# A change to a kernel

A Trainium2 kernel in Tile. Each change is traced through the code before it is run; then its result is given, and at the end why.

## The inputs

From the reference program:

~~~python
D_MODEL = 1024
BATCH = 1
SEQ = 512
DEPTH = 2
DEEPNORM_ALPHA = (2 * DEPTH) ** 0.25
DEEPNORM_BETA = (8 * DEPTH) ** -0.25
LN_EPS = 1e-5
ROPE_THETA = 500000.0
ROPE_FRACTION = 4
RWKV_HEAD_DIM = 64
RWKV_DIM = D_MODEL // 2
RWKV_HEADS = RWKV_DIM // RWKV_HEAD_DIM
DECAY_LORA = max(32, int(round(1.8 * D_MODEL ** 0.5 / 32)) * 32)
ICLR_LORA = max(32, int(round(1.8 * D_MODEL ** 0.5 / 32)) * 32)
GATE_LORA = max(32, int(round(0.6 * D_MODEL ** 0.8 / 32)) * 32)
RWKV_GN_EPS = 64e-5
RWKV_PROJ_COLS = 3 * RWKV_DIM + DECAY_LORA + ICLR_LORA + GATE_LORA
MOBA_HEAD_DIM = 128
MOBA_WIDTH = D_MODEL - RWKV_DIM
MOBA_HEADS = MOBA_WIDTH // MOBA_HEAD_DIM
MOBA_BLOCK = 256
MOBA_TOPK = 3
MOBA_Q_CHUNK = 16
AB_IN_COLS = RWKV_PROJ_COLS + 3 * MOBA_WIDTH
AB_OUT_COLS = RWKV_DIM + MOBA_WIDTH
DIL_PAIRS = ((128, 1), (512, 4), (2048, 16))
DIL_GROUPS = len(DIL_PAIRS)
DIL_HEAD_DIM = 128
DIL_HEADS = D_MODEL // DIL_HEAD_DIM
C_WIDTH = DIL_HEADS * DIL_HEAD_DIM
def setup_inputs(seed=0):
    out = dict(first_inputs(seed))
    for name, value in second_inputs(seed + 1).items():
        if name != "x":
            out[name + "_2"] = value
    return out
def setup_inputs(seed=0):
    import zlib
    import numpy as np
    out = dict(_drawn_inputs(seed))
    spreads = {}
    factors = {'ab_w_up': 8.0,
     'ab_a0': 6.435,
     'ab_k_k': 156.455,
     'ab_k_a': 8.0,
     'ab_lnx_g': 8.0,
     'ab_lnx_b': 8.0,
     's5_lambda_re_2': 200.0,
     'mix_gain_2': 3.59,
     'ln_mix_post_2': 3.131,
     'ln_ffn_pre_2': 3.376,
     'ln_ffn_post_2': 48.163,
     's5_lambda_im_2': 24.221,
     's5_b_re_2': 33.704,
     's5_b_im_2': 34.184,
     's5_c_re_2': 34.68,
     's5_c_im_2': 33.864,
     's5_log_dt_2': 24.345}
    for name, (base, spread) in spreads.items():
        noise = np.random.default_rng([zlib.crc32(name.encode()), seed]).standard_normal(out[name].shape)
        drawn = base * np.exp(spread * noise) if base else spread * noise
        out[name] = jnp.asarray(drawn.astype(out[name].dtype))
    for name, factor in factors.items():
        out[name] = (out[name] * factor).astype(out[name].dtype)
    return out
~~~

## The kernel

This version passes the check below. Parts that the changes do not touch are left out, as marked.

~~~python
import math
import numpy as np
import concourse.bass as bass
import concourse.tile as tile
from concourse import mybir
from contextlib import ExitStack
F32 = mybir.dt.float32
F32R = mybir.dt.float32r
BF16 = mybir.dt.bfloat16
I32 = mybir.dt.int32
AF = mybir.ActivationFunctionType
ALU = mybir.AluOpType
AX = mybir.AxisListType
PSUM = bass.MemoryType.PSUM
P = 128
T = 512
NT = 4
D = 1024
ALPHA = 4.0 ** 0.25
NEG = -1e30
BY_HALVES_W = 6
BY_HALVES_M = 4
# ... lines 23 to 28 stand in the diff
RACE_DIL = (0.5, 0.1, 1.0)
RACE_B = (0.5, 0.1, 1.0)
def bc(ap, n):
    return ap.unsqueeze(len(ap.shape)).to_broadcast(list(ap.shape) + [n])
def make_consts():
    packs = {}
    def add(pack, name, a):
# ... lines 36 to 38 left out
        packs.setdefault(pack, []).append((name, full))
    i = np.arange(P)
    p_, c_ = i[:, None], i[None, :]
    c32 = np.arange(32)[None, :]
    same64 = (p_ // 64) == (c_ // 64)
    add("all", "ident", np.eye(P))
    add("all", "i32", (p_ % 32) == c32)
    a = p_ % 32
    for h in (1, 2, 4, 8, 16):
        add("all", f"lev{h}", (a // (2 * h) == c32 // (2 * h)) & ((a // h) % 2 == 0) & ((c32 // h) % 2 == 1))
    add("all", "hsel", np.stack([i < 64, i >= 64], 1))
    add("all", "rst64", np.broadcast_to((np.arange(T) % 64 != 0)[None, :], (P, T)))
    add("all", "caus", np.where(c_ > p_, NEG, 0.0))
# ... lines 52 to 69 left out
    add("b2", "caust", np.where(p_ > c_, NEG, 0.0))
# ... lines 71 to 80 left out
    for pk, items in packs.items():
        at = 0
        for name, a in items:
            where[name] = (pk, at, at + a.shape[1])
            at += a.shape[1]
# ... lines 86 to 88 left out
class Kern:
    def __init__(self, tc, ctx, consts):
# ... lines 91 to 93 left out
        self.gemm = None
        self.psG = ctx.enter_context(tc.tile_pool(name="psG", bufs=2, space=PSUM))
# ... lines 96 to 112 left out
    def c(self, name):
        pack, a, b = CCOL[name]
        return self.ct[pack][:, a:b]
    def mps(self, name):
        return self.psM.tile([P, 512], F32, name=name, tag="ps")
# ... lines 118 to 131 left out
    def rsqrt1(self, pool, x, scale, eps, tag):
# ... lines 133 to 135 left out
        if scale is None:
            nc.vector.tensor_scalar(m, x[:, 0:1], x[:, 1:2], eps, op0=ALU.add, op1=ALU.add)
        else:
            nc.vector.tensor_scalar(m, x, scale, eps, op0=ALU.mult, op1=ALU.add)
# ... lines 140 to 146 left out
    def wpools(self, ctx, raws, his, los, side="left", free=False):
        n = self.wn = self.wn + 1
        def pool(name, bufs):
            return ctx.enter_context(self.tc.tile_pool(name=f"{name}{n}", bufs=bufs, side=side))
        def ring(r, pools, bufs):
            e = [pools, [-1 if free else self.turn] * bufs]
            r.append(e)
# ... lines 154 to 158 left out
    def take(self, ring):
        self.turn += 1
        e = min(ring, key=lambda e: min(e[1]))
        e[1].remove(min(e[1]))
        e[1].append(self.turn)
        return e[0]
    def wfetch(self, w, ci, unit=None, cap=8):
# ... lines 166 to 170 left out
        for k in range(0, kt, step) if unit is None else [unit * step]:
            m = min(step, kt - k)
            pr = self.take(self.wr)
            raw = pr.tile([P, self.WE], F32, name="wr", tag="wr")[:, 0 : m * n]
            self.nc.sync.dma_start(out=raw.rearrange("p (k n) -> p k n", k=m), in_=src[:, k : k + m, :])
            out.append((raw, m, n))
        return out
    def wsplit(self, fetched, pool=False):
        nc = self.nc
        out = []
        for raw, m, n in fetched:
            ph, pl = self.take(self.wp)
            hi = ph.tile([P, self.WE], F32R, name="wh", tag="wh")[:, 0 : m * n]
            lo = pl.tile([P, self.WE], F32R, name="wl", tag="wl")[:, 0 : m * n]
            nc.scalar.copy(hi, raw)
            eng = nc.gpsimd if pool else nc.vector
            eng.tensor_tensor(lo, raw, hi.bitcast(F32), op=ALU.subtract)
            out += [(hi[:, j * n : j * n + n], lo[:, j * n : j * n + n]) for j in range(m)]
        return out
    def wload(self, w, ci, pool=False):
        return self.wsplit(self.wfetch(w, ci), pool)
    def split(self, hi, lo, src):
        self.nc.scalar.copy(hi, src)
        self.nc.vector.tensor_tensor(lo, src, hi.bitcast(F32), op=ALU.subtract)
    def gemm_w(self, ps, w, c0, m, x, t0=0, tn=T, start=True, stop=True):
        nc = self.nc
        n = len(w)
        xh, xl = x
        for k, (h, l) in enumerate(w):
            hs, ls = h[:, c0 : c0 + m], l[:, c0 : c0 + m]
            a, b = xh[:, k, t0 : t0 + tn], xl[:, k, t0 : t0 + tn]
# ... lines 202 to 216 stand in the diff
            nxt = None
            ps = self.psG.tile([P, 512], F32, name="gemm", tag="g")
            n = len(w)
            for k, (h, l) in enumerate(w):
                nc.tensor.matmul(ps[0:m], lhsT=h[:, 0:m], rhs=xh[:, k, :], start=k == 0, stop=False)
# ... lines 222 to 235 stand in the diff
        self.po = [p.tile([P, 512], F32, name="pjps", tag="g" if p is self.psG else "ps") for p in pools]
        units = list(dict.fromkeys(k // 2 for k in order))
        wk, nxt = {}, self.wfetch(w, 0, units.pop(0))
        for n, k in enumerate(order):
            if k // 2 not in wk:
                wk[k // 2] = self.wsplit(nxt)
                nxt = self.wfetch(w, 0, units.pop(0)) if units else None
# ... lines 243 to 246 left out
            for t, ps in enumerate(self.po):
# ... lines 248 to 250 left out
    def race(self, chains, over, keep, hop, ls):
        t, owed, ready, waits, waited, stuck = 0.0, 0.0, [0.0] * len(chains), set(), set(), 0
        while any(chains):
            ready += [t] * (len(chains) - len(ready))
            live = [i for i, c in enumerate(chains) if c and i not in waits]
            i = min(live, key=lambda j: ready[j]) if live else None
            if self.gemm is not None and (i is None or ready[i] > t or owed > 0.6):
                r = next(self.gemm, None)
                if r is None:
                    self.gemm = over()
# ... lines 261 to 279 left out
            else:
# ... lines 281 to 283 left out
                at = max(t, ready[i]) if r[0] else ready[i]
                if r[0]:
                    t = at + r[0]
                    owed += keep * r[0]
                ready[i] = at + max(r[0], ls * r[1]) + hop
        while self.gemm is not None:
            if next(self.gemm, None) is None:
                self.gemm = over()
    def gemm_x(self, ps, x, t0, w, c0=0, n=512, start=True, stop=True):
# ... lines 293 to 295 left out
        for k, (h, l) in enumerate(w):
# ... lines 297 to 300 left out
def pack_chunks(w, chunks):
    out, spec, off = [], [], 0
    for r0, kt, c0, n in chunks:
        out.append(w[r0 : r0 + kt * P, c0 : c0 + n].reshape(kt, P, n).transpose(1, 0, 2).ravel())
        spec.append((off, kt, n))
        off += P * kt * n
    return np.ascontiguousarray(np.concatenate(out)), spec
def rwkv_order():
    o = list(range(1536, 1664))
    for p in range(4):
        s = slice(p * 128, p * 128 + 128)
# ... lines 312 to 324 left out
def rwkv(K, ctx, x, win, first, par_d, wup_d, gup_d, yT, heads, done, load, more):
# ... lines 326 to 328 left out
    sp = ctx.enter_context(tc.tile_pool(name="rw1", bufs=1))
    s2 = ctx.enter_context(tc.tile_pool(name="rw2", bufs=2))
# ... lines 331 to 351 left out
    def mixed(R, name, mt, m=P, pool=None):
        def evac(ps):
            z = (pool or s2).tile([P, T], F32, name=name)
            nc.scalar.activation(z[0:m], ps[0:m], AF.Copy, scale=omm[0:m, mt : mt + 1])
            nc.vector.scalar_tensor_tensor(
                z[0:m, 1:T], ps[0:m, 0 : T - 1], par[0:m, mt : mt + 1], z[0:m, 1:T], op0=ALU.mult, op1=ALU.add
            )
            R[name] = z
        return mt, m, evac
    def tmaj(src):
        ps = K.mps("ptm")
# ... lines 363 to 365 left out
    def gate(R):
        for j, m in ((0, P), (1, 32)):
# ... lines 368 to 371 left out
            nc.scalar.activation(z, z, AF.Tanh, scale=0.5)
            nc.vector.tensor_scalar(z, z, 0.5, 0.5, op0=ALU.mult, op1=ALU.add)
            yield 0, 0.6
    def prep(p, R):
# ... lines 376 to 378 left out
        cs = slice(p * P, p * P + P)
        pw = K.mps("pw")
# ... lines 381 to 384 left out
        nc.scalar.activation(ld, pw, AF.Tanh, scale=0.5, bias=hw0[:, p : p + 1])
        pa = K.mps("pa")
        nc.tensor.matmul(pa, lhsT=wup[64:128, cs], rhs=wa[64:128, :], start=True, stop=True)
        yield 0.85, 0.85
        nc.scalar.activation(tha, pa, AF.Tanh, scale=0.5, bias=ha0[:, p : p + 1])
# ... lines 390 to 394 left out
        mid = s2.tile([P, 8], F32, name="mid")
# ... lines 396 to 400 left out
        nc.vector.tensor_tensor(cum, cum, bc(mid, 64), op=ALU.subtract)
# ... lines 402 to 404 left out
        nc.scalar.activation(e2, cumf, AF.Exp, scale=-1.0)
# ... lines 406 to 417 left out
        nc.scalar.activation(sq, zk, AF.Square, scale=pc("k_k", p))
# ... lines 419 to 447 left out
        R.update(at=at_, bt=bt, kt=kt, rt=rt, wc=wc, bk=bk, kk=kk_tm, v=v_tm)
# ... lines 449 to 452 left out
        ps = tmaj(R["at"])
# ... lines 454 to 476 left out
    def core(p, R, Z):
# ... lines 478 to 482 left out
        for h in range(2):
# ... lines 484 to 495 left out
            pv = ps[:, 0:256].rearrange("p (w t c) -> p w t c", w=2, t=NT)
# ... lines 497 to 500 left out
        nc.vector.tensor_tensor(xc, xc, cn("i32").unsqueeze(1).to_broadcast([P, 8, 32]), op=ALU.add)
# ... lines 502 to 504 left out
        for lev in (2, 4, 8, 16, 32):
# ... lines 506 to 547 left out
        both = [(s, s // 4, s % 4, c, slice(64 * c, 64 * c + 64)) for s in range(8) for c in range(2)]
# ... lines 549 to 598 left out
        pi = K.mps("py").rearrange("p (s v) -> p s v", s=8)
# ... lines 600 to 642 left out
        s1 = s2.tile([P, 8], F32, name="gs1")
# ... lines 644 to 648 left out
        nc.vector.tensor_tensor(ykf, ykf, bc(s1, 64), op=ALU.subtract)
# ... lines 650 to 659 left out
        nc.vector.tensor_tensor(ykf, ykf, bc(rs, 64), op=ALU.mult)
# ... lines 661 to 666 left out
        nc.scalar.activation(yo, pyt, AF.Identity, scale=pc("lg", p), bias=pc("lb", p))
# ... lines 668 to 683 left out
    tasks = [mixed(wa_, "rwa", 0, P, sp)]
# ... lines 685 to 691 left out
    K.gemm = K.stream(win, tasks, x, first)
# ... lines 693 to 715 left out
def moba(K, ctx, c0, rope_d, yT, done):
    nc, tc = K.nc, K.tc
    sp = ctx.enter_context(tc.tile_pool(name="mo1", bufs=1))
    s2 = ctx.enter_context(tc.tile_pool(name="mo2", bufs=2))
# ... lines 720 to 722 left out
    scale = 128**-0.5
    over = [False] * 4
    def product(R, h, j):
        n = ("mq", "mk", "mvt")[j]
        def evac(ps):
            R[n] = s2.tile([P, T], F32, name=n)
            nc.scalar.copy(R[n], ps)
        return c0 + 3 * h + j, P, evac, lambda: h < 2 or over[h - 2]
    def head(h, R):
# ... lines 732 to 746 left out
        pv = K.mps("mopv")
# ... lines 748 to 784 left out
    res = []
    for h in range(4):
        R = {}
        res.append(([product(R, h, j) for j in range(3)], head(h, R)))
    return res, lambda: nc.sync.dma_start(out=rope, in_=rope_d.rearrange("p (w t) -> p w t", w=2))
class Stream:
    def __init__(self, K, ctx):
        self.K = K
        self.p = ctx.enter_context(K.tc.tile_pool(name="res", bufs=1))
        self.sm = ctx.enter_context(K.tc.tile_pool(name="ressm", bufs=2))
        self.x = self.p.tile([P, NT, D], F32, name="xres")
        self.sums = self.p.tile([P, NT, 3], F32, name="sums")
# ... lines 797 to 803 left out
        self.region.enter_context(self.K.tc.manual_schedule(engines={self.K.nc.vector.engine}))
# ... lines 805 to 823 left out
        K, nc = self.K, self.K.nc
# ... lines 825 to 837 left out
    def transposed(self, t, act, src=None):
        K, nc = self.K, self.K.nc
        src = self.x[:, t, :] if src is None else src
        for h in range(2):
# ... lines 842 to 847 left out
            pv = ps.rearrange("p (k t) -> p k t", k=4)
# ... lines 849 to 852 left out
        self.K.nc.scalar.activation(junk, src, AF.Square, scale=D**-0.5, accum_out=ss[:, c : c + 1])
    def pre_norm(self, pool, t, g, act):
        K, nc = self.K, self.K.nc
# ... lines 856 to 873 left out
        K, nc = self.K, self.K.nc
# ... lines 875 to 885 left out
    def residual(self, t, c, ps, f=ALPHA):
        xs = self.x[:, t, 512 * c : 512 * c + 512]
        self.K.nc.vector.scalar_tensor_tensor(xs, xs, f, ps, op0=ALU.mult, op1=ALU.add, accum_out=self.sums[:, t, c : c + 1])
# ... lines 889 to 894 left out
        K = self.K
# ... lines 896 to 900 left out
    def mlp(self, pool, act, tiles, hidden, w2, sink, done, fuse, ordered=False):
        K, nc = self.K, self.K.nc
# ... lines 903 to 933 left out
    def sq_relu_mlp(self, pool, act, w1, w2, done, nf, fuse, between=None):
        K, nc = self.K, self.K.nc
        first = {}
        def hidden(m):
# ... lines 938 to 940 left out
            if m == 0:
                for i in range(nf):
                    first[i] = K.mps("mlp0") if i < 4 else K.psG.tile([P, 512], F32, name="mlp0", tag="g")
# ... lines 944 to 959 left out
    def swiglu(self, pool, act, w1, w2, acc, whole, done):
        K, nc = self.K, self.K.nc
        first = []
        def hidden(m):
            if m == 0:
                for i in range(BY_HALVES_W):
                    n = ("ffg", "ffu")[i % 2]
                    first.append(K.mps(n) if i < 4 else K.psG.tile([P, 512], F32, name=n, tag="g"))
# ... lines 968 to 989 left out
class Halves:
    def __init__(self, K, yT):
        self.K, self.y, self.ys, self.ready, self.have = K, yT, None, [], set()
# ... lines 993 to 997 left out
    def done(self, i):
        if self.ys is None:
            self.ready.append(i)
# ... lines 1001 to 1006 left out
class Lane:
    def __init__(self, K, ctx, n, side, banks=2):
        self.K, self.side = K, side
        self.p = ctx.enter_context(K.tc.tile_pool(name=f"ps{n}", bufs=banks, space=PSUM))
        self.a = ctx.enter_context(K.tc.tile_pool(name=f"pa{n}", bufs=1, space=PSUM))
    def ps(self, name):
        return self.p.tile([P, 512], F32, name=name, tag="ps")
    def acc(self, name):
        return self.a.tile([P, 512], F32, name=name, tag="pa")
    def pool(self, ctx, name, bufs=1):
        return ctx.enter_context(self.K.tc.tile_pool(name=name, bufs=bufs, side=self.side))
# ... lines 1018 to 1023 left out
def dilated(K, ctx, S, x, win, rope_d, yT, ys, w_out):
    nc, tc = K.nc, K.tc
    K.constants(ctx, "dil")
    sp = ctx.enter_context(tc.tile_pool(name="di1", bufs=1))
    s2 = ctx.enter_context(tc.tile_pool(name="di2", bufs=2))
# ... lines 1029 to 1032 left out
    scale = 128**-0.5
    R, at = {}, [0]
    def evac(h, j):
        def f(ps):
            z = s2.tile([P, T], F32, name=f"dz{j}")
            nc.scalar.copy(z.rearrange("p (t r i) -> p t r i", t=NT, r=4), ps.rearrange("p (t i r) -> p t r i", t=NT, r=4))
            if j < 4:
                sh = s2.tile([32, T], F32, name="dsh")
                nc.vector.stream_shuffle(sh, z[0:32], swap)
                nc.gpsimd.tensor_tensor(sh, sh, rope[:, 1, :], op=ALU.mult)
                nc.vector.tensor_tensor(z[0:32], z[0:32], rope[:, 0, :], op=ALU.mult)
                nc.gpsimd.tensor_tensor(z[0:32], z[0:32], sh, op=ALU.add)
            R[h, j] = z
        return f
    def head(h, L):
# ... lines 1048 to 1052 left out
        pv = L.ps("dipv")
        for t in range(NT):
            nc.tensor.transpose(pv[:, t * P : t * P + P], vt[:, t * P : t * P + P], ident)
        yield 0.45, 0.6
        nc.scalar.copy(v.rearrange("p t d -> p (t d)"), pv)
# ... lines 1058 to 1071 left out
        ps = score(0)
        yield 0.7, 0.8
        for t in range(NT):
# ... lines 1075 to 1079 left out
            nc.vector.tensor_tensor_reduce(
                s_[:, 0:w], ps[:, 0:w], K.c(f"dil{t}"), scale=scale, scalar=-3e38, op0=ALU.add, op1=ALU.max, accum_out=st[:, 0:1]
# ... lines 1082 to 1085 left out
            nc.scalar.activation(s_[:, 0:w], s_[:, 0:w], AF.Exp, bias=st[:, 1:2], accum_out=st[:, 2:3])
# ... lines 1087 to 1092 left out
            nc.vector.tensor_tensor(
                e.rearrange("p (b r i) -> p b r i", r=4, i=32),
                s_[:, n0 : n0 + n].rearrange("p (b i) -> p b i", i=32).unsqueeze(2).to_broadcast([P, t + 1, 4, 32]),
                cl.unsqueeze(1).unsqueeze(3).to_broadcast([P, t + 1, 4, 32]), op=ALU.mult,
# ... lines 1097 to 1108 left out
            nc.scalar.copy(pT[:, h0 : 4 * n], pt[:, h0 : 4 * n])
# ... lines 1110 to 1113 left out
        nc.scalar.copy(yT[:, h, :].rearrange("p (t i r) -> p t r i", t=NT, r=4), po.rearrange("p (t r i) -> p t r i", t=NT, r=4))
        at[0] = h + 1
# ... lines 1116 to 1119 left out
    first = {j: K.mps("dips") for j in js[:4]}
    S.halves([(ps, K.wload(win, j), P) for j, ps in first.items()], x)
    for j in js[:4]:
        evac(0, j)(first[j])
    K.shared(False)
    with ExitStack() as c:
        L = Lane(K, c, "D", "left", 3)
        pp = c.enter_context(tc.tile_pool(name="psP", bufs=2, space=PSUM))
        tasks = [(5 * h + j, P, evac(h, j), lambda h=h: at[0] > h - 2) for h in range(8) for j in js]
        K.gemm = K.stream(win, tasks[4:], x)
        more = [K.early(w_out, ys, have, lambda: True, [K.psG, K.psG, pp, pp])]
        K.race([[head(h, L) for h in range(8)]], lambda: more.pop() if more else None, *RACE_DIL)
        wk = K.wload(w_out, 1)
        for t, ps in enumerate(K.po):
# ... lines 1134 to 1136 left out
W2 = {n: 128 * i for i, n in enumerate(
    "u0 u1 hq0 hq1 hf0 hf1 hi0 hi1 hg0 hg1 fq0 fq1 fk0 fk1 fv0 fv1 mq0 mq1 mk0 mk1 mv0 mv1 mo0 mo1".split())}
W2I = {n: i for i, n in enumerate(list(W2) + ["gates"])}
# ... lines 1140 to 1151 left out
    for j in range(3):
        r[32 * j : 32 * j + 4, 28] = gb[4 * j : 4 * j + 4]
    return r
class Block2:
    def __init__(self, K, ctx, S, x, win, par_d, yT):
# ... lines 1157 to 1163 stand in the diff
        self.sp = ctx.enter_context(K.tc.tile_pool(name="b2", bufs=1))
# ... lines 1165 to 1175 stand in the diff
        nc.gpsimd.memset(self.ones, 1.0)
        self.fneg = self.sp.tile([4, T], F32, name="fneg")
        self.negM = self.sp.tile([4, T], F32, name="mnM")
        self.bm = self.sp.tile([P, NT, 2, 4], F32, name="mbm")
    def pc(self, n, i=0):
        a = PAR2[n][0] + i
        return self.par[:, a : a + 1]
    def run(self, s5prep, glu_d, w_out, ctx_ps, act_ys):
        K = self.K
        A, B = Lane(K, ctx_ps, "A", "left"), Lane(K, ctx_ps, "B", "right")
# ... lines 1186 to 1192 stand in the diff
                return None
            self.Y.start(act_ys())
            return K.early(w_out, self.Y.ys, self.Y.have, lambda: self.Y.poll() and not chains[0], [K.psG, K.psG, A.p, A.p])
        K.race(chains, over, *RACE_B)
    def evac(self, n):
        R, nc, j = self.R, self.nc, int(n[2])
        def f(ps):
            o = R[n[0]]
            if n[0:2] in ("hi", "fv", "mv"):
                z = o.tile([P, T], F32, name="valt", tag="valt", bufs=2)
                nc.scalar.copy(z, ps)
            elif n[0:2] in ("hf", "hq"):
                z = o.tile([P, T], F32, name=n[0:2], tag=n[0:2], bufs=2)
                nc.scalar.copy(z, ps)
            elif n[0:2] == "hg":
                z = o.tile([P, T], F32, name="hgt", tag="hq", bufs=2)
                nc.scalar.activation(z, ps, AF.Tanh, scale=0.5)
                nc.vector.scalar_tensor_tensor(z, z, 1.0, ps, op0=ALU.add, op1=ALU.mult)
            elif n[0:2] in ("fq", "fk"):
                z = []
                for hh in range(2):
                    a = o.tile([P, T], F32, name=n[0:2] + str(hh), tag=n[0:2] + str(hh), bufs=2)
                    (nc.scalar.copy if hh else nc.vector.tensor_copy)(a[0:64], ps[64 * hh : 64 * hh + 64])
                    h = 2 * j + hh
                    if n[1] == "q":
                        nc.gpsimd.memset(a[64:65], 1.0)
                    else:
                        nc.sync.dma_start(out=a[64:65], in_=self.fneg[h : h + 1])
                    z.append(a)
            elif n[0:2] in ("mq", "mk"):
                z = o.tile([P, T], F32, name=n[0:2], tag=n[0:2], bufs=2)
                w = lambda tap: self.pc("conv", 4 * (2 * (n[1] == "k") + j) + tap)
                nc.scalar.activation(z, ps, AF.Copy, scale=w(3))
                for d in (1, 2, 3):
                    nc.vector.scalar_tensor_tensor(z[:, d:T], ps[:, 0 : T - d], w(3 - d), z[:, d:T], op0=ALU.mult, op1=ALU.add)
                th = o.tile([P, T], F32, name="mth", tag="mth", bufs=2)
                nc.scalar.activation(th, z, AF.Tanh, scale=0.5)
                nc.vector.scalar_tensor_tensor(z, th, 1.0, z, op0=ALU.add, op1=ALU.mult)
            else:
                z = o.tile([P, T], F32, name="mgt", tag="mgt", bufs=2)
                nc.scalar.activation(z, ps, AF.Tanh, scale=0.5)
            R[n] = z
        return f
# ... lines 1236 to 1239 left out
        K, nc = self.K, self.nc
# ... lines 1241 to 1248 left out
    def logsig(self, pool, z, n, tag, e, out):
# ... lines 1250 to 1252 left out
        nc.scalar.activation(e[0:n], e[0:n], AF.Exp, scale=-1.0)
        nc.scalar.activation(e[0:n], e[0:n], AF.Ln, bias=1.0)
        yield 0, 2.6
        nc.vector.scalar_tensor_tensor(out[0:n], z[0:n], 0.0, e[0:n], op0=ALU.min, op1=ALU.subtract)
    def gates(self, L):
        K, nc = self.K, self.nc
        with ExitStack() as c:
            sp = L.pool(c, "gates")
# ... lines 1261 to 1271 left out
            nc.scalar.copy(B, cum[64:68])
            nc.scalar.copy(beta, z[32:36])
            yield 0, 1.2
            nc.vector.tensor_tensor(beta, beta, B, op=ALU.subtract)
# ... lines 1276 to 1286 left out
    def head_norm(self, pool, o, tag):
        K, nc = self.K, self.nc
        of = o.rearrange("p t h d -> p (t h) d")
# ... lines 1290 to 1297 left out
        nc.vector.tensor_tensor(of, of, bc(r, 64), op=ALU.mult)
        yield 0, 4
    def back(self, L, o, i):
        K, nc = self.K, self.nc
        ps = L.ps("bkp")
# ... lines 1303 to 1305 left out
    def fox(self, L):
        K, nc, R = self.K, self.nc, self.R
        with ExitStack() as c:
            s1 = L.pool(c, "fx1")
            s2 = L.pool(c, "fx2", 2)
            ident, scale = K.c("ident"), 0.125
# ... lines 1312 to 1315 left out
            for h in range(4):
                i, hh = h // 2, h % 2
                yield from self.want(f"fq{i}", f"fk{i}")
                q, k = R[f"fq{i}"][hh][0:65], R[f"fk{i}"][hh][0:65]
# ... lines 1320 to 1328 left out
                for t in range(NT):
# ... lines 1330 to 1332 left out
                    nc.vector.tensor_scalar(st[:, 1, t : t + 1], st[:, 0, t : t + 1], -scale, None, op0=ALU.mult)
                    nxt = score(t + 1) if t < NT - 1 else None
                    yield (0.21 * (t + 2) if t < NT - 1 else 0), 0.7 + 0.13 * (t + 1)
                    p_ = s2.tile([P, n], F32, name=f"fp{t}")
                    nc.scalar.activation(p_, ps[:, 0:n], AF.Exp, scale=scale, bias=st[:, 1, t : t + 1], accum_out=st[:, 2, t : t + 1])
                    pr.append(p_)
                    ps = nxt
# ... lines 1340 to 1348 left out
                for t in range(NT):
                    pT = s2.tile([P, T], F32, name="fxpt")
                    (nc.scalar.copy if t % 2 else nc.vector.tensor_copy)(pT[:, 0 : P * (t + 1)], pt[:, 0 : P * (t + 1)])
# ... lines 1352 to 1357 left out
                nc.vector.tensor_tensor(o[:, :, h, :], po[:, 0:256].rearrange("p (t d) -> p t d", t=NT), bc(st[:, 3], 64), op=ALU.mult)
            yield from self.head_norm(s1, o, "fx")
            for i in range(2):
                ps = self.back(L, o, i)
                yield 0.45, 0.7
                nc.scalar.activation(self.y[:, 4 + i, :], ps, AF.Copy, scale=self.pc("gain", 4 + i))
                self.Y.done(4 + i)
    def mlstm(self, L):
        K, nc, R = self.K, self.nc, self.R
        with ExitStack() as c:
# ... lines 1368 to 1378 left out
            for h in range(4):
                i, hh = h // 2, h % 2
                yield from self.want(f"mq{i}", f"mk{i}")
                r = slice(64 * hh, 64 * hh + 64)
# ... lines 1383 to 1386 left out
                cm = K.c("caust").unsqueeze(1).to_broadcast([P, NT, P])
# ... lines 1388 to 1396 left out
                for b in range(NT):
# ... lines 1398 to 1400 left out
                    nc.scalar.activation(wd[:, 0:P], md[:, b, :], AF.Exp, bias=bias)
                    if n > P:
                        nc.scalar.activation(wd[:, P:n], pf[:, (b + 1) * P : T], AF.Exp, bias=bias)
                    nxt = score(b + 1) if b < NT - 1 else None
                    yield (0.21 * (NT - 1 - b)), 0.5 + 0.1 * (NT - b)
                    nc.vector.scalar_tensor_tensor(wd, ps[:, 0:n], 1.0 / 32, wd, op0=ALU.mult, op1=ALU.mult)
                    pts.append(wd)
                    ps = nxt
# ... lines 1409 to 1417 left out
                nc.scalar.copy(nd[:, :, h, :], po2)
            em = s1.tile([P, NT, 4], F32, name="mem")
            nc.scalar.activation(em, self.bm[:, :, 1, :], AF.Exp, scale=-1.0)
# ... lines 1421 to 1427 left out
            nc.vector.tensor_tensor(o.rearrange("p t h d -> p (t h) d"), ndf[:, :, 0:64], bc(em.rearrange("p t h -> p (t h)"), 64), op=ALU.mult)
            yield 0, 2
            yield from self.head_norm(s1, o, "ml")
            for i in range(2):
# ... lines 1432 to 1434 left out
                t2 = s1.tile([P, T], F32, name="mgb")
                nc.scalar.activation(t2, ps, AF.Copy, scale=self.hgain[:, 6 + i : 7 + i])
                yield 0, 0.7
                nc.vector.scalar_tensor_tensor(self.y[:, 6 + i, :], R[f"mo{i}"], 1.0, t2, op0=ALU.add, op1=ALU.mult)
                self.Y.done(6 + i)
    def hgrn(self, L):
        K, nc, R = self.K, self.nc, self.R
        with ExitStack() as c:
# ... lines 1443 to 1446 left out
            nc.vector.tensor_tensor(lb[:, 0], lg, lg, op=ALU.subtract)
            nc.scalar.activation(lb[:, 0], lb[:, 0], AF.Exp)
            nc.vector.reciprocal(lb[:, 1], lb[:, 0])
            nc.vector.tensor_tensor(lb[:, 1], lb[:, 0], lb[:, 1], op=ALU.mult)
            nc.vector.tensor_tensor(lb[:, 2], lb[:, 1], lb[:, 1], op=ALU.subtract)
# ... lines 1452 to 1456 left out
            ptd = s1.tile([P, 2, 2, NT, 32], F32, name="hptd")
            pt0 = s1.tile([P, 2, NT, P], F32, name="hpt0")
            nc.gpsimd.memset(pt0, 0.0)
            for i in range(2):
# ... lines 1461 to 1466 left out
                nc.gpsimd.tensor_tensor(k, ls, z, op=ALU.subtract)
                nc.vector.tensor_scalar(z, z, -1.0, 60.0, op0=ALU.mult, op1=ALU.min)
                yield 0, 1.2
                nc.scalar.activation(z, z, AF.Exp)
                nc.scalar.activation(z, z, AF.Ln, scale=lb[:, 2, i : i + 1], bias=1.0)
                nc.scalar.activation(k, k, AF.Exp)
# ... lines 1473 to 1487 left out
                nc.vector.tensor_copy(o128[:, :, 3], t128[:, :, 2])
                o256 = off[:, 2]
                for c_ in (2, 1, 0):
                    nc.vector.tensor_tensor(o256[:, c_ : c_ + 1], o256[:, c_ + 1 : c_ + 2], tot[:, c_ : c_ + 1], op=ALU.add)
                nc.vector.tensor_copy(o256[:, 5:6], tot[:, 4:5])
# ... lines 1493 to 1522 stand in the diff
                        b5 = b.rearrange("p (n w m) l -> p n w m l", w=2, m=m)
                        f5 = off[:, {64: 0, 128: 1, 256: 2}[h]].rearrange("p (n w m) -> p n w m", w=2, m=m)
                        for n in range(256 // h):
                            nc.vector.tensor_tensor(e5[:, n, 0], bc(f5[:, n, 0], 64), b5[:, n, 0], op=ALU.subtract)
                            if m == 1:
                                nc.gpsimd.tensor_copy(e5[:, n, 1], b5[:, n, 1])
                            else:
# ... lines 1530 to 1547 stand in the diff
                    w_ = s1.tile([P, T], F32, name=f"hw{h}" if h >= 32 else "hws", bufs=1 if h >= 32 else 2)
                    wv, kv, qv, ev = (a.rearrange("p (n w h) -> p n w h", w=2, h=h) for a in (w_, k, q, e))
                    nc.vector.tensor_tensor(wv[:, :, 0], ev[:, :, 0], kv[:, :, 0], op=ALU.mult)
                    nc.vector.tensor_tensor(wv[:, :, 1], ev[:, :, 1], qv[:, :, 1], op=ALU.mult)
                    if todo:
                        masked(todo[0], pv)
                    lev[h], e = w_, en
                    todo = (h, w_, w_) if h < 32 else None
                    yield 0, 1.1
                for hh in range(2):
                    for g in range(4):
                        (nc.gpsimd.tensor_copy if g % 2 else nc.vector.tensor_copy)(
                            pt0[32 * g : 32 * g + 32, hh, :, 32 * g : 32 * g + 32], ptd[32 * g : 32 * g + 32, i, hh]
# ... lines 1561 to 1563 left out
                for hh in range(2):
                    head = 2 * i + hh
                    r = slice(64 * hh, 64 * hh + 64)
                    ps = L.acc("hgm")
                    for t in range(NT):
                        a = t * P
                        for g in (0, 2):
                            s = a + 32 * g
                            nc.tensor.matmul(
                                ps[32 * g : 32 * g + 32, a : a + 32], lhsT=lev[32][r, s : s + 32], rhs=lev[32][r, s + 32 : s + 64],
                                start=True, stop=True, tile_position=(64 * hh, 32 * g),
                            )
                        nc.tensor.matmul(
                            ps[0:64, a + 64 : a + 128], lhsT=lev[64][r, a : a + 64], rhs=lev[64][r, a + 64 : a + 128],
                            start=True, stop=True, tile_position=(64 * hh, 0),
                        )
                    yield 0.8, 0.9
                    pv = ps.rearrange("p (t c) -> p t c", t=NT)
                    for g in (0, 2):
                        nc.scalar.copy(pt0[32 * g : 32 * g + 32, hh, :, 32 * g + 32 : 32 * g + 64], pv[32 * g : 32 * g + 32, :, 0:32])
                    nc.scalar.copy(pt0[0:64, hh, :, 64:128], pv[0:64, :, 64:128])
                    far_ = s1.tile([P, 768], F32, name="hfar")
                    far = [far_[:, a : b_] for a, b_ in ((0, 384), (384, 640), (640, 768))]
                    for a in range(3):
                        ps = L.ps("hgf")
                        s = slice(a * P, a * P + P)
                        n = 384 - a * P
                        if a != 1:
                            nc.tensor.matmul(ps[:, 0:P], lhsT=lev[128][r, s], rhs=lev[128][r, a * P + P : a * P + 2 * P], start=True, stop=True)
                        if a < 2:
                            nc.tensor.matmul(ps[:, n - 256 : n], lhsT=lev[256][r, s], rhs=lev[256][r, 256:512], start=True, stop=True)
                        yield 0.5, 0.6
                        (nc.scalar.copy if a % 2 else nc.vector.tensor_copy)(far[a], ps[:, 0:n])
                    yield 0, 0.5
                    po = L.acc("hgo")
                    for t in range(NT):
                        for a in range(t + 1):
                            lhs = pt0[:, hh, t, :] if a == t else far[a][:, (t - a - 1) * P : (t - a) * P]
                            nc.tensor.matmul(po[:, 64 * t : 64 * t + 64], lhsT=lhs, rhs=v[:, a, head, :], start=a == 0, stop=a == t)
                        yield 0.21 * (t + 1), 0.21 * (t + 1)
                    nc.scalar.copy(o[:, :, head, :], po[:, 0:256].rearrange("p (t d) -> p t d", t=NT))
            yield from self.head_norm(s1, o, "hg")
            for i in range(2):
# ... lines 1607 to 1609 left out
                t2 = s1.tile([P, T], F32, name="hgb", tag="hk")
                nc.scalar.activation(t2, ps, AF.Copy, scale=self.hgain[:, 2 + i : 3 + i])
                yield 0, 0.7
                nc.vector.tensor_tensor(self.y[:, 2 + i, :], t2, R[f"hg{i}"], op=ALU.mult)
                self.Y.done(2 + i)
    def s5(self, L, prep, glu_d):
        K, nc = self.K, self.nc
        with ExitStack() as c:
# ... lines 1618 to 1620 left out
            U = s1.tile([P, 2, 4, 2, 64], F32, name="sU")
            uv = u.rearrange("p i (c l) -> p i l c", l=8)
            WTs = []
            for i in range(2):
                WT = s1.tile([P, 4, 2, 2 * P], F32, name="sWT", tag="mats", bufs=2)
                nc.sync.dma_start(out=WT, in_=WTd[:, i])
                WTs.append(WT)
            R1 = s1.tile([P, 2, 8, 64], F32, name="sR1")
# ... lines 1629 to 1642 stand in the diff
                for q in range(4):
                    for w in range(2):
                        for h in range(2):
                            nc.tensor.matmul(
                                pf[:, q, w], lhsT=WTs[i][:, q, h, w * P : w * P + P], rhs=U[:, i, q, 1 - h], start=h == 0, stop=h == 1)
                    yield 0.85, 0.85
                (nc.scalar.copy if i % 2 else nc.vector.tensor_copy)(Fx[:, :, 4 * i : 4 * i + 4, :], pf.rearrange("p q w c -> p w q c"))
            CAs = []
            for i in range(2):
                CAs.append(s1.tile([P, 9, 4, 2, 32], F32, name="sCA", tag="mats", bufs=2))
                nc.sync.dma_start(out=CAs[i], in_=CAd[:, i])
            G = s1.tile([P, 2, 8, 64], F32, name="sG", tag="sU")
            t1 = s1.tile([P, 8, 64], F32, name="st1")
            t2 = s1.tile([P, 8, 64], F32, name="st2")
# ... lines 1657 to 1667 stand in the diff
            for w in range(2):
                g = G[:, w].rearrange("p j c -> p (j c)")
                nc.vector.tensor_tensor_scan(g, D0.rearrange("p j c -> p (j c)"), g, 0.0, op0=ALU.mult, op1=ALU.add)
            yield 0, 2.2
            X = Fx
# ... lines 1673 to 1675 left out
            for i in range(2):
# ... lines 1677 to 1680 left out
                pv = ps.rearrange("p (c l) -> p c l", l=8)
                for d in range(8):
                    nc.tensor.matmul(pv[:, :, d:8], lhsT=KT[:, d, :], rhs=uc[:, i, :, 0 : 8 - d], start=d == 0, stop=False)
                    yield 0.11 * (8 - d), 0.11 * (8 - d)
                for l in range(8):
                    for w in range(2):
                        for q in range(4):
                            nc.tensor.matmul(
                                pv[32 * q : 32 * q + 32, 1:64, l], lhsT=CA[:, l + 1, q, w, :], rhs=X[:, w, 4 * i + q, 0:63], start=False,
# ... lines 1690 to 1702 left out
            nc.scalar.activation(sq, sq, AF.Tanh, scale=math.sqrt(2.0 / math.pi))
# ... lines 1704 to 1707 left out
            for m in range(2):
# ... lines 1709 to 1712 left out
                nc.scalar.activation(sq[:, m], ps, AF.Tanh, scale=0.25)
# ... lines 1714 to 1750 left out
def s5_prepare(K, ctx, par_d, scratch):
# ... lines 1752 to 1754 left out
    t2 = ctx.enter_context(tc.tile_pool(name="s5u", bufs=2))
# ... lines 1756 to 1761 left out
    S = tp.tile([P, 24, 8], F32, name="s5s")
# ... lines 1763 to 1766 left out
    sc.activation(dt, par[:, 16:24], AF.Exp)
    V.tensor_tensor(x1, lr, dt, op=ALU.mult)
    V.tensor_tensor(th, li, dt, op=ALU.mult)
    sc.activation(mag, x1, AF.Exp)
    sc.activation(e8, x1, AF.Exp, scale=8.0)
    yield
    V.tensor_scalar(kk, th, 1.0 / (2 * math.pi), 12582912.0, op0=ALU.mult, op1=ALU.add)
    V.tensor_scalar(kk, kk, 12582912.0, None, op0=ALU.subtract)
# ... lines 1775 to 1803 left out
    V.tensor_tensor(n1, n1, n2, op=ALU.subtract)
# ... lines 1805 to 1808 left out
    def cmul(o_r, o_i, a_r, a_i, b_r, b_i, shape, V=V, i_r=None, i_i=None):
# ... lines 1810 to 1819 left out
        V.tensor_tensor(o_r, v1, v2, op=ALU.subtract)
        V.tensor_tensor(v1, a_r, b_i if i_i is None else i_i, op=ALU.mult)
        nc.gpsimd.tensor_tensor(v2, a_i, b_r if i_r is None else i_r, op=ALU.mult)
        V.tensor_tensor(o_i, v1, v2, op=ALU.add)
    cmul(pw[:, 0, :, 2], pw[:, 1, :, 2], ar, ai, ar, ai, [8])
    for m in (2, 4):
        br, bi = (pw[:, w, :, m : m + 1].to_broadcast([P, 8, m]) for w in range(2))
# ... lines 1827 to 1841 left out
    pv = lambda a: par[:, 24 + P * a : 24 + P * a + P].rearrange("p (j e) -> p j e", j=8)
# ... lines 1843 to 1893 left out
def program(tc, A):
    nc = tc.nc
    with ExitStack() as top:
        K = Kern(tc, top, A["consts"])
# ... lines 1898 to 1907 left out
        with ExitStack() as c:
            _, y = ymix(c)
            Y = Halves(K, y)
            first = K.wfetch(A["ab_w_in"], 0, cap=4)
            for k in range(8):
                nc.sync.dma_start(out=y[:, k], in_=A["xT"][k * P : k * P + P])
            first = K.wsplit(first)
# ... lines 1915 to 1923 left out
        S = Stream(K, top)
# ... lines 1925 to 2013 left out
    I = {k: np.asarray(v) for k, v in I.items()}
# ... lines 2015 to 2024 left out
    two = [(0, 8, 0, 512), (0, 8, 512, 512)]
# ... lines 2026 to 2050 left out
def bind(aps, spec):
    A = {n: (ap, spec[n]) if n in spec else ap for n, ap in aps.items()}
# ... lines 2053 to 2065 left out
~~~

## The check

Each version is built for the chip and then run in the instruction-level simulator with its race detector on. The run must end, and the outputs must be finite and agree with the reference within bounds. A version can fail by a data race, a semaphore race, a deadlock, NaN or inf, wrong values, a read of memory that it has not written, or a refusal by the build. The simulator fills memory that was never written with NaN and refuses most reads of bytes that still belong to an earlier tile. Tile gives a tile its slot at its first write; tiles of one tag take their slots in the order in which the code first writes them, while other ready work may be reordered; a deadlock over slots is found when the kernel is built. The race detector takes semaphore waits and drains, with what follows from them, as order. Queue order serves between TensorE's matmuls and transposes, except in the row-tile case below; on another engine it does not order a compute instruction's write after an earlier compute instruction's read, whatever the distance. It also counts as data races, when nothing orders them, two engines on one PSUM bank and 32-partition quadrant, reads included; two matmuls from different row tiles of one tiling mode into one bank and quadrant; and two Pool instructions in which different Q7 cores both read or both write the same 16 partitions, the cores being counted from each operand's start partition. A wait on an engine's compute instruction covers its earlier compute instructions. Most reads of SBUF or PSUM bytes last written under another tensor's name are refused, padding included.

## Change 1, to the kernel above

~~~diff
--- before.py
+++ after.py
@@ -23,6 +23,7 @@
 LATE = 2
 LO_POOL = (0, 1, 2, 3, 4, 5)
 LO_POOL_B = (0, 1, 2)
+AHEAD = 300
 LOW = 600
 POOLS = (2, 3, 2, 2, 2, 2, 0, 2, 2, 1, 3, 3, 0, 3, 3, 2, 5, 5)
 RACE_RWKV = (0.65, 0.05, 0.9)
@@ -202,15 +203,18 @@
             nc.tensor.matmul(ps, lhsT=hs, rhs=a, start=start and k == 0, stop=False)
             nc.tensor.matmul(ps, lhsT=hs, rhs=b, start=False, stop=False)
             nc.tensor.matmul(ps, lhsT=ls, rhs=a, start=False, stop=stop and k == n - 1)
-    def stream(self, win, tasks, x, first=None, late=None):
+    def stream(self, win, tasks, x, first=None, late=None, ahead=0):
         nc = self.nc
+        def take(late):
+            with self.tc.high_priority(offset=ahead):
+                late[0](late[1])
         xh, xl = x
         w = first or self.wload(win, tasks[0][0])
         for i, task in enumerate(tasks):
             m, evac = task[1:3]
             if len(task) > 3 and not task[3]():
                 if late and i:
-                    late[0](late[1])
+                    take(late)
                     late = None
                 while not task[3]():
                     yield 0
@@ -222,14 +226,15 @@
                 nc.tensor.matmul(ps[0:m], lhsT=h[:, 0:m], rhs=xl[:, k, :], start=False, stop=False)
                 nc.tensor.matmul(ps[0:m], lhsT=l[:, 0:m], rhs=xh[:, k, :], start=False, stop=k == n - 1)
                 if k == 0 and late:
-                    late[0](late[1])
+                    take(late)
                 if k == 0 and i + 1 < len(tasks):
                     nxt = self.wfetch(win, tasks[i + 1][0])
                 if k == n - 2 and nxt:
-                    w = self.wsplit(nxt)
+                    with self.tc.high_priority(offset=ahead):
+                        w = self.wsplit(nxt)
                 yield 0.64
             late = (evac, ps)
-        late[0](late[1])
+        take(late)
     def early(self, w, ys, have, free, pools, order=range(8)):
         while not free():
             yield 0
@@ -1157,7 +1162,7 @@
         self.K, self.nc, self.x, self.win, self.y = K, K.nc, x, win, yT
         self.R, self.Y = {}, Halves(K, yT)
         nc = K.nc
-        first = {n: K.mps("b2ps") for n in ("gates", "u0", "u1")}
+        first = {n: K.mps("b2ps") for n in ("u0", "u1", "gates")}
         first["hf0"] = K.psG.tile([P, 512], F32, name="gemm", tag="g")
         S.halves([(ps, K.wload(win, W2I[n], i in LO_POOL_B), 96 if n == "gates" else P) for i, (n, ps) in enumerate(first.items())], x)
         K.constants(ctx, "b2")
@@ -1165,11 +1170,11 @@
         self.par = self.sp.tile([P, 29], F32, name="par2")
         nc.sync.dma_start(out=self.par, in_=par_d)
         self.hf0 = first["hf0"]
+        self.u = self.sp.tile([P, 2, T], F32, name="su")
+        for i, copy in enumerate((nc.scalar.copy, nc.vector.tensor_copy)):
+            copy(self.u[:, i], first[f"u{i}"])
         self.gz = self.sp.tile([P, T], F32, name="gz")
         nc.scalar.activation(self.gz[0:96], first["gates"][0:96], AF.Identity, bias=self.pc("gb")[0:96])
-        self.u = self.sp.tile([P, 2, T], F32, name="su")
-        for i in range(2):
-            nc.scalar.copy(self.u[:, i], first[f"u{i}"])
         self.hgain = self.sp.tile([P, 8], F32, name="hgain")
         nc.scalar.activation(self.hgain, self.par[:, 16:24], AF.Copy, scale=0.5)
         self.ones = self.sp.tile([P, T], F32, name="ones")
@@ -1186,7 +1191,7 @@
         order = "hi0 hi1 hq0 hf1 hq1 hg0 hg1".split()
         order += "fv0 fv1 fk0 fq0 fk1 fq1 mk0 mq0 mv0 mv1 mk1 mq1 mo0 mo1".split()
         tasks = [(W2I[n], P, self.evac(n), (lambda m=n[0]: m in self.R)) for n in order]
-        K.gemm = K.stream(self.win, tasks, self.x, late=(self.evac("hf0"), self.hf0))
+        K.gemm = K.stream(self.win, tasks, self.x, late=(self.evac("hf0"), self.hf0), ahead=AHEAD)
         chains = [[self.s5(A, s5prep, glu_d), self.fox(A)], [self.gates(B), self.hgrn(B), self.mlstm(B)]]
         def over():
             if self.Y.ys is not None:
@@ -1493,30 +1498,28 @@
                 for c_ in (6, 7):
                     nc.vector.tensor_tensor(o256[:, c_ : c_ + 1], o256[:, c_ - 1 : c_], tot[:, c_ - 1 : c_], op=ALU.add)
                 def diagonal(a, c_):
-                    res = []
-                    for hh in range(2):
-                        r = slice(64 * hh, 64 * hh + 64)
-                        ps = L.ps("hgd")
-                        for n in range(16):
-                            s = slice(32 * n, 32 * n + 32)
-                            g = n % 4
+                    ps = L.ps("hgd")
+                    for n in range(16):
+                        s = slice(32 * n, 32 * n + 32)
+                        g = n % 4
+                        for hh in range(2):
+                            r = slice(64 * hh, 64 * hh + 64)
+                            at = P * hh + 32 * (n // 4)
                             nc.tensor.matmul(
-                                ps[32 * g : 32 * g + 32, 32 * (n // 4) : 32 * (n // 4) + 32], lhsT=a[r, s], rhs=c_[r, s],
+                                ps[32 * g : 32 * g + 32, at : at + 32], lhsT=a[r, s], rhs=c_[r, s],
                                 start=True, stop=True, tile_position=(64 * hh, 32 * g),
                             )
-                        res.append(ps[:, 0:P].rearrange("p (t c) -> p t c", t=NT))
-                    return res
+                    return ps[:, 0 : 2 * P].rearrange("p (a c) -> p a c", a=8)
                 def masked(h, pv):
-                    for hh in range(2):
-                        if h == 0:
-                            nc.vector.tensor_tensor(ptd[:, i, hh], pv[hh], K.c("i32").unsqueeze(1).to_broadcast([P, NT, 32]), op=ALU.mult)
-                        else:
-                            lm = s2.tile([P, NT, 32], F32, name="hlm")
-                            nc.vector.tensor_tensor(lm, pv[hh], K.c(f"lev{h}").unsqueeze(1).to_broadcast([P, NT, 32]), op=ALU.mult)
-                            nc.gpsimd.tensor_tensor(ptd[:, i, hh], ptd[:, i, hh], lm, op=ALU.add)
+                    d = ptd[:, i].rearrange("p a t c -> p (a t) c")
+                    if h == 0:
+                        nc.vector.tensor_tensor(d, pv, K.c("i32").unsqueeze(1).to_broadcast([P, 8, 32]), op=ALU.mult)
+                    else:
+                        lm = s1.tile([P, 8, 32], F32, name="hlm")
+                        nc.vector.tensor_tensor(lm, pv, K.c(f"lev{h}").unsqueeze(1).to_broadcast([P, 8, 32]), op=ALU.mult)
+                        nc.vector.tensor_tensor(d, d, lm, op=ALU.add)
                 def expo(h):
                     e = s2.tile([P, T], F32, name="he")
-                    ev = e.rearrange("p (n w h) -> p n w h", w=2, h=h)
                     if h >= 64:
                         m = h // 64
                         e5 = e.rearrange("p (n w m l) -> p n w m l", w=2, m=m, l=64)
@@ -1530,18 +1533,24 @@
                                 nc.gpsimd.tensor_copy(e5[:, n, 1, 0], b5[:, n, 1, 0])
                                 nc.vector.tensor_tensor(e5[:, n, 1, 1:m], bc(f5[:, n, 1, 1:m], 64), b5[:, n, 1, 1:m], op=ALU.add)
                     else:
-                        bv = b.rearrange("p c l -> p (c l)").rearrange("p (n w h) -> p n w h", w=2, h=h)
-                        mid = bc(bv[:, :, 0, h - 1], h)
-                        nc.vector.tensor_tensor(ev[:, :, 0], mid, bv[:, :, 0], op=ALU.subtract)
-                        nc.gpsimd.tensor_tensor(ev[:, :, 1], bv[:, :, 1], mid, op=ALU.subtract)
+                        bv = b.rearrange("p c l -> p (c l)").rearrange("p (n w) -> p n w", w=2 * h)
+                        mid = bc(bv[:, :, h - 1], 2 * h)
+                        nc.vector.tensor_tensor(e.rearrange("p (n w) -> p n w", w=2 * h), bv, mid, op=ALU.subtract)
                     return e
+                def grow(e, h):
+                    if h >= 64:
+                        nc.scalar.activation(e, e, AF.Exp)
+                    else:
+                        ev = e.rearrange("p (n w h) -> p n w h", w=2, h=h)
+                        for w in range(2):
+                            nc.scalar.activation(ev[:, :, w], ev[:, :, w], AF.Exp, scale=1.0 if w else -1.0)
                 lev = {}
                 todo = (0, k, q)
                 hs = (16, 8, 4, 2, 1, 32, 64, 128, 256)
                 e = expo(hs[0])
                 yield 0, 1.0
                 for n, h in enumerate(hs):
-                    nc.scalar.activation(e, e, AF.Exp)
+                    grow(e, h)
                     en = expo(hs[n + 1]) if n < 8 else None
                     pv = diagonal(*todo[1:]) if todo else None
                     yield (1.1 if todo else 0), 1.1
@@ -1629,14 +1638,11 @@
             D0 = s1.tile([P, 8, 64], F32, name="sD0")
             for a, b in ((R1, R1d), (D0, D0d)):
                 nc.sync.dma_start(out=a, in_=b)
-            n = 0
             for q in range(4):
                 for e in range(4):
-                    for i in range(2):
-                        cp = nc.vector.tensor_copy if n % 2 else nc.scalar.copy
-                        cp(U[32 * e : 32 * e + 32, i, q], uv[32 * q : 32 * q + 32, i, 3 - e : 8 : 4, :])
-                        n += 1
-                yield 0, 1.0
+                    cp = nc.scalar.copy if e % 2 else nc.vector.tensor_copy
+                    cp(U[32 * e : 32 * e + 32, :, q], uv[32 * q : 32 * q + 32, :, 3 - e : 8 : 4, :])
+            yield 0, 1.0
             Fx = s1.tile([P, 2, 8, 64], F32, name="sF")
             for i in range(2):
                 pf = L.ps("s5f").rearrange("p (q w c) -> p q w c", q=4, w=2)
@@ -1657,11 +1663,11 @@
             yield 0, 0.6
             def cmul(o, a, b, conj):
                 nc.vector.tensor_tensor(t1, a[:, 0], b[:, 0], op=ALU.mult)
-                nc.gpsimd.tensor_tensor(t2, a[:, 1], b[:, 1], op=ALU.mult)
+                nc.vector.tensor_tensor(t2, a[:, 1], b[:, 1], op=ALU.mult)
                 yield 0, 1.3
                 nc.vector.tensor_tensor(o[:, 0], t1, t2, op=ALU.add if conj else ALU.subtract)
                 nc.vector.tensor_tensor(t1, a[:, 0], b[:, 1], op=ALU.mult)
-                nc.gpsimd.tensor_tensor(t2, a[:, 1], b[:, 0], op=ALU.mult)
+                nc.vector.tensor_tensor(t2, a[:, 1], b[:, 0], op=ALU.mult)
                 yield 0, 1.5
                 nc.vector.tensor_tensor(o[:, 1], t1, t2, op=ALU.subtract if conj else ALU.add)
             yield from cmul(G, R1, Fx, True)
~~~

### Trace

1. The diff, hunk by hunk.
- `AHEAD = 300`: a new constant, used as a priority offset.
- `stream`: the late evacuations and `wsplit(nxt)` move inside `high_priority(offset=ahead)`. Touched: psG tag "g" (2 slots), tags "wh" and "wl".
- `Block2.__init__`: the order of `first` becomes u0, u1, gates, hf0. Touched: three "ps" tiles, and the index `i` tested against `LO_POOL_B`.
- The copies into `su` move ahead of `gz`; the u1 copy moves to VectorE.
- `run`: passes `ahead=AHEAD`.
- `diagonal`: one PSUM tile "hgd" for both `hh`, columns `at = P*hh + 32*(n//4)`, with `hh` innermost.
- `masked`: one op over [P, 8, 32]; `lm` moves from s2 to s1; the add moves to VectorE.
- `expo` for h < 64: one subtract `bv - mid`; the new `grow` applies the sign in the Exp.
- `s5`: each U copy covers both `i`; three yields are removed.
- `cmul`: the `t2` products move from GpSimd to VectorE.

2. `stream`. The callers in `rwkv` and `dilated` keep `ahead=0`. Only Block2 uses 300. Can a raised priority let `w = self.wsplit(nxt)` or an evacuation run before its inputs? Priority alters the order among ready work, while the dependencies come from tile accesses: `nc.scalar.copy(hi, raw)` still follows the DMA into `raw`, and tiles of tag "wh" are first written in code order. The code order of `take(late)` against the next `self.psG.tile` is unchanged. The body of `high_priority` is not printed, so nothing more is drawn from it.

3. `Block2.__init__`. With `LO_POOL_B = (0, 1, 2)`, u0, u1 and gates all take `pool=True` in either order, and hf0 at index 3 does not. The width is chosen by name: `96 if n == "gates" else P`. The evacuations now follow the allocation order. ScalarE reads `first["u0"]` while VectorE reads `first["u1"]`: are these one bank? They are two live [P, 512] fp32 tiles of 2048 bytes per partition, one bank each, so the two readers are on different banks. The writes `self.u[:, 0]` and `self.u[:, 1]` are disjoint. `self.par` is still loaded before `pc("gb")` reads it. `S.halves` is left out.

4. `diagonal`, run by hand. `ps = L.ps("hgd")` is one [P, 512] fp32 tile, a single bank.
- n=0, g=0, hh=0: output partitions 0:32, columns 0:32; operands on partitions 0:64; `tile_position=(0, 0)`.
- n=0, g=0, hh=1: output partitions 0:32, columns 128:160; operands on partitions 64:128; `tile_position=(64, 0)`.
- n=1, g=1: partitions 32:64, columns 0:32 at (0, 32), then columns 128:160 at (64, 32).
- n=9, g=1: partitions 32:64, columns 64:96 at (0, 32), then 192:224 at (64, 32).
- n=15, g=3: partitions 96:128, columns 96:128 at (0, 96), then 224:256 at (64, 96).

The returned view `ps[:, 0:256]` as (a=8, c=32) has a = 4*hh + n//4, which matches `"p a t c -> p (a t) c"` on `ptd[:, i]`. All 256 columns of all four quadrants are written. Each matmul has `start=True, stop=True`, so clearing the bits of the bank harms no open group. The indexing is right.

5. Are the two matmuls of one `n` ordered? Both have a 64-row by 32-column tile, so the tiling mode is the same. Their row tiles differ (0 and 64), and they write the same bank and the same quadrant `32*g`, back to back. The Trainium skill, "PSUM — Partial Sum Buffer", states that different row tiles cannot access one bank at the same time, that software has to synchronise them, and that such a pair on one bank and quadrant was measured to raise the collision error. The Trainium skill, "TensorE: Matmul & The Clock Gate", states that matmuls on distinct row groups run concurrently, starting a few nanoseconds apart. Queue order therefore does not separate them, and the check says the same of its detector.

Does any line supply a wait? Tile gives two TensorE instructions on one PSUM tile queue order only. The two outputs are disjoint columns, and no instruction of another engine, no yield and no drain stands between the `hh=0` and `hh=1` matmuls. Both read `a` and `c_`, written before the first. In the old code `ps = L.ps("hgd")` stood inside the `hh` loop, so each row tile had a tile of its own, both alive until `masked`; that line was the protection and it has moved out. Nothing printed replaces it.

When is it met? `todo = (0, k, q)` is set before the loop over `hs`, so `diagonal(k, q)` is called at n=0 (h=16) for i=0. `todo` stays set after h = 16, 8, 4, 2, 1, giving six calls per `i`, each with 16 such pairs. The conflict lies in the instruction stream itself and appears on every schedule.

6. `masked`. At h=0 `d` is written whole from `pv` and `i32` before any add reads it. Each multiply has one PSUM input and one SBUF broadcast, which VectorE allows. `lm` in s1 is written, read by the add, then its slot is free for the next call, so a single slot cannot block. It takes 1024 bytes per partition against 2 × 512 before. The add has `d` and `lm` both starting at partition 0.

7. `expo` and `grow`. For h=16, w=32, n=16: `mid` is element 15 of each group of 32, the same as the old `bv[:, :, 0, h-1]`. For h=1, `mid` is element 0 of each pair; for h=32, element 31 of each 64. The first half now holds b − mid, and `scale=-1.0` at w=0 restores exp(mid − b). The second half holds b − mid with scale 1.0, as before. For h ≥ 64 `grow` is the old single Exp. The name `ev` removed from `expo` was used in its `else` branch, and the loop below rebinds `ev` itself; the values are unchanged.

8. U copies. `uv` is [P, i=2, l=8, c=64]. At e=0 the slice `3:8:4` gives l = 3, 7; at e=3 it gives 0, 4. Source and destination are both [32, 2, 2, 64], three free dimensions. All 16 pairs (q, e) cover U whole before the "s5f" matmuls. Start partitions are 0, 32, 64 or 96, and each copy has a single input. Fewer yields only change how the chains interleave.

9. `cmul`. `t1` and `t2` are both written on VectorE, read by the combine, then rewritten. That write after a read on one engine is a tracked tile dependency, for which Tile emits the wait. Operands and signs are as before.

10. Weighing. Steps 2, 3 and 6 to 9 close, with only the unprinted priority helper left open. Step 5 finds two matmuls from row tiles 0 and 64 writing one bank and quadrant of "hgd" with queue order alone, certain on every schedule at the first `diagonal` call. Shapes, engines and space give the build no printed reason to refuse. The forecast is a data race reported as a PSUM bank conflict between row tiles in `hgrn`.

Verdict before the run: it fails with a data race (chance of passing: 5 in 100).

### Result

The version failed with a data race.

~~~text
PsumBankConflict: PSUM bank conflict (core 0): PE WRITE(hgd_14292) and the earlier PE WRITE(hgd_14292) both use PSUM bank 6, partitions 0-31, and nothing orders them: the earlier instruction is PE instruction #8911 and engine PE is only synchronized with PE instructions through #8880. PSUM collision: two Tensor Engine matmuls from different row tiles (stationary operands at SBUF partitions 0 and 64, tiling mode 64x32) write the same PSUM bank quadrant (partitions 0-31 and 0-31) without ordering. The PE array runs different row tiles of one tiling mode concurrently; on trn2 this is NRT error 1004 (PSUM_COLLISION) at 4 or more fp32 columns per matmul and silently wrong sums at 1-2 columns.
Prior Instruction I-14293 :  PE Matmult wait:S[Activation_49]>=787 out=[dt.float32@hgd_14292_set:[[512, 32], [1, 32]]] in=[dt.float32@hq_14251_set:[[512, 64], [1, 32]], dt.float32@hk_14090_set:[[512, 64], [1, 32]]] start_tensor_calc=True stop_tensor_calc=True tile_size=(64, 32) tile_position=(0, 0) 
Current Instruction I-14294 :  PE Matmult out=[dt.float32@hgd_14292_set+128:[[512, 32], [1, 32]]] in=[dt.float32@hq_14251_set+32768:[[512, 64], [1, 32]], dt.float32@hk_14090_set+32768:[[512, 64], [1, 32]]] start_tensor_calc=True stop_tensor_calc=True tile_size=(64, 32) tile_position=(64, 0) 
~~~

## Trying a fix

Step 5 found this fault. I-14293, at (0, 0) with operands from partition 0, and I-14294, at (64, 0) from partition 64, write hgd_14292 at columns 0 and 128 of bank 6, partitions 0-31. Each `hh` needs a bank of its own.

~~~diff
--- before.py
+++ after.py
@@ -1499,5 +1499,5 @@
                     nc.vector.tensor_tensor(o256[:, c_ : c_ + 1], o256[:, c_ - 1 : c_], tot[:, c_ - 1 : c_], op=ALU.add)
                 def diagonal(a, c_):
-                    ps = L.ps("hgd")
+                    ps = [L.ps("hgd") for hh in range(2)]
                     for n in range(16):
                         s = slice(32 * n, 32 * n + 32)
@@ -1505,17 +1505,17 @@
                         for hh in range(2):
                             r = slice(64 * hh, 64 * hh + 64)
-                            at = P * hh + 32 * (n // 4)
+                            at = 32 * (n // 4)
                             nc.tensor.matmul(
-                                ps[32 * g : 32 * g + 32, at : at + 32], lhsT=a[r, s], rhs=c_[r, s],
+                                ps[hh][32 * g : 32 * g + 32, at : at + 32], lhsT=a[r, s], rhs=c_[r, s],
                                 start=True, stop=True, tile_position=(64 * hh, 32 * g),
                             )
-                    return ps[:, 0 : 2 * P].rearrange("p (a c) -> p a c", a=8)
+                    return [z[:, 0:P].rearrange("p (t c) -> p t c", t=NT) for z in ps]
                 def masked(h, pv):
                     d = ptd[:, i].rearrange("p a t c -> p (a t) c")
-                    if h == 0:
-                        nc.vector.tensor_tensor(d, pv, K.c("i32").unsqueeze(1).to_broadcast([P, 8, 32]), op=ALU.mult)
-                    else:
-                        lm = s1.tile([P, 8, 32], F32, name="hlm")
-                        nc.vector.tensor_tensor(lm, pv, K.c(f"lev{h}").unsqueeze(1).to_broadcast([P, 8, 32]), op=ALU.mult)
+                    lm = s1.tile([P, 8, 32], F32, name="hlm") if h else d
+                    mask = K.c(f"lev{h}" if h else "i32").unsqueeze(1).to_broadcast([P, NT, 32])
+                    for hh in range(2):
+                        nc.vector.tensor_tensor(lm[:, NT * hh : NT * hh + NT], pv[hh], mask, op=ALU.mult)
+                    if h:
                         nc.vector.tensor_tensor(d, d, lm, op=ALU.add)
                 def expo(h):
~~~

Row tiles 0 and 64 now write separate live PSUM tiles, so no pair shares a bank and quadrant. Lane B has two "ps" banks, as many as the passing kernel held across one `diagonal` call, and `masked` frees both before the next. SBUF totals stay as in the failing build. The joint add, `grow` and the rest of the change remain. What weighs against it is a fault behind the first, most likely from the reordered schedule or left-out lines. Chance of passing: 87 in 100.

The patched version passed the check.

The pass confirms that two "hgd" tiles remove the row-tile conflict and that no second fault stops the check; the patched version was not run on a chip. It cures the fault and adds no wait between the two `hh` streams. It gives up the single bank and the one multiply over [P, 8, 32], now two per call; the joint VectorE add and `lm` in `s1` stay. The other hunks passed only together.

## Why change 1 failed

Under the rule in the Trainium skill, "PSUM — Partial Sum Buffer", matmuls from different row tiles of one tiling mode may not use one bank and quadrant at once, and software must order them; disjoint columns do not help. Before the change, `ps = L.ps("hgd")` inside the `hh` loop gave each row tile its own tile. A chip would be harmed too: each matmul writes 32 fp32 columns, and error 1004 comes from 4 up.

The trace in hindsight. The forecast was right. Step 5 decided it, on the pair that step 4 listed first, and it holds; the call is likely the first, `diagonal(k, q)`. Steps 2 and 3 rested on code that is not printed, `high_priority` and `S.halves`; step 10 wrongly named only the first as left open. Step 6 took `lm` to have a single slot, but the line that opens `s1` in `hgrn` is left out. Step 7 did not see the lines of `hgrn` that are left out. The patched version alters only `diagonal` and `masked`, so its simulator pass closes those doubts for the check. The `lm` in `s1` and the VectorE add of step 6 also remain there, while the joint multiply of that step is split by `hh`.

To carry over. When a change merges PSUM tiles that matmuls write, list `tile_position` and output partitions for each matmul. Matmuls from different row tiles of one tiling mode must not share a bank and quadrant unless a wait or a drain orders them, even at disjoint columns.
